# A change to a kernel

A Trainium2 kernel in raw Bass. Each change is traced through the code before it is run; then its result is given, and at the end why.

## The inputs

From the reference program:

~~~python
D_MODEL = 1024
BATCH = 1
SEQ = 512
DEPTH = 2
DEC_BATCH = 1
DEC_SEQ = 64
PAST_LEN = 256
CHUNK = 64
N_MEM = 256
HEAD_DIM = 64
SB_HEADS = 8
SB_WIDTH = SB_HEADS * HEAD_DIM
CONV_WIDTH = 256
CONV_K = 3
HG_HEADS = 4
HG_WIDTH = HG_HEADS * HEAD_DIM
MIX_WIDTH = SB_WIDTH + CONV_WIDTH + HG_WIDTH
MEM_HEADS = 4
MEM_HEAD_DIM = D_MODEL // MEM_HEADS
D_FF = 2816
Q_BLOCK = 128
N_SUBLAYERS = 4
EPS = 1e-6
F_FLOOR = 1e-30
IN_SPLITS = (SB_WIDTH,) * 3 + (CONV_WIDTH,) * 3 + (HG_WIDTH,) * 4
IN_WIDTH = sum(IN_SPLITS)
IN_OFFSETS = tuple(int(o) for o in np.cumsum(IN_SPLITS)[:-1])
kernel_name = "hybrid_stream_sb_conv_hgrn2_step"
_drawn_inputs = setup_inputs
def setup_inputs(seed: int = 0) -> dict:
    key = jax.random.key(seed)
    ks = jax.random.split(key, 32)
    f32 = jnp.float32
    def nrm(k, shape, scale=1.0):
        return jax.random.normal(k, shape, f32) * scale
    def wt(k, shape, fan_in):
        return jax.random.normal(k, shape, f32) * fan_in ** -0.5
    def gain(k, shape):
        return 1.0 + 0.01 * jax.random.normal(k, shape, f32)
    return {
        "x_prompt": nrm(ks[0], (BATCH, SEQ, D_MODEL)),
        "x_sample": nrm(ks[1], (DEC_BATCH, DEC_SEQ, D_MODEL)),
        "mem_prompt": nrm(ks[2], (BATCH, N_MEM, D_MODEL)),
        "cache_sb_k": nrm(ks[3], (DEPTH, DEC_BATCH, PAST_LEN, SB_HEADS, HEAD_DIM)),
        "cache_sb_v": nrm(ks[4], (DEPTH, DEC_BATCH, PAST_LEN, SB_HEADS, HEAD_DIM)),
        "cache_mem_k": nrm(ks[5], (DEPTH, DEC_BATCH, N_MEM, MEM_HEADS, MEM_HEAD_DIM)),
        "cache_mem_v": nrm(ks[6], (DEPTH, DEC_BATCH, N_MEM, MEM_HEADS, MEM_HEAD_DIM)),
        "state_conv": nrm(ks[7], (DEPTH, DEC_BATCH, CONV_K - 1, CONV_WIDTH)),
        "state_hgrn": nrm(ks[8], (DEPTH, DEC_BATCH, HG_HEADS, HEAD_DIM, HEAD_DIM), 0.5),
        "norm_pre": gain(ks[9], (DEPTH, N_SUBLAYERS, D_MODEL)),
        "norm_post": gain(ks[10], (DEPTH, N_SUBLAYERS, D_MODEL)),
        "ffn1_gu": wt(ks[11], (DEPTH, D_MODEL, 2 * D_FF), D_MODEL),
        "ffn1_down": wt(ks[12], (DEPTH, D_FF, D_MODEL), D_FF),
        "w_in": wt(ks[13], (DEPTH, D_MODEL, IN_WIDTH), D_MODEL),
        "conv_w": wt(ks[14], (DEPTH, CONV_K, CONV_WIDTH), CONV_K),
        "hg_lb": nrm(ks[15], (DEPTH, HG_WIDTH), 0.1),
        "hg_norm": gain(ks[16], (DEPTH, HG_WIDTH)),
        "w_out": wt(ks[17], (DEPTH, MIX_WIDTH, D_MODEL), MIX_WIDTH),
        "mem_norm": gain(ks[18], (DEPTH, D_MODEL)),
        "w_mk": wt(ks[19], (DEPTH, D_MODEL, D_MODEL), D_MODEL),
        "w_mv": wt(ks[20], (DEPTH, D_MODEL, D_MODEL), D_MODEL),
        "w_mq": wt(ks[21], (DEPTH, D_MODEL, D_MODEL), D_MODEL),
        "w_mo": wt(ks[22], (DEPTH, D_MODEL, D_MODEL), D_MODEL),
        "ffn2_gu": wt(ks[23], (DEPTH, D_MODEL, 2 * D_FF), D_MODEL),
        "ffn2_down": wt(ks[24], (DEPTH, D_FF, D_MODEL), D_FF),
    }
def setup_inputs(seed=0):
    import zlib
    import numpy as np
    out = dict(_drawn_inputs(seed))
    spreads = {}
    factors = {'norm_post': 3.597, 'hg_norm': 8.0, 'mem_norm': 4.87, 'cache_sb_k': 3.784}
    for name, (base, spread) in spreads.items():
        noise = np.random.default_rng([zlib.crc32(name.encode()), seed]).standard_normal(out[name].shape)
        drawn = base * np.exp(spread * noise) if base else spread * noise
        out[name] = __import__('jax').numpy.asarray(drawn.astype(out[name].dtype))
    for name, factor in factors.items():
        out[name] = (out[name] * factor).astype(out[name].dtype)
    return out
~~~

## The kernel

This version passes the check below. Parts that the changes do not touch are left out, as marked.

~~~python
from contextlib import ExitStack
import concourse.bass as bass
from concourse import mybir
F32 = mybir.dt.float32
F32R = mybir.dt.float32r
BF16 = mybir.dt.bfloat16
U8 = mybir.dt.uint8
ALU = mybir.AluOpType
ACT = mybir.ActivationFunctionType
AX = mybir.AxisListType
P = 128
D = 1024
DEPTH = 2
KD = D // P
SEQ, DEC, PAST, NMEM = 512, 64, 256, 256
T = SEQ + DEC
# ... lines 17 to 20 left out
SBH, HD = 8, 64
NCH = SEQ // P
# ... lines 23 to 27 left out
Q0, B0, HQ0, K0, C0, HF0, H0, HG0, V0, HI0 = 0, 4, 6, 8, 12, 14, 16, 18, 20, 24
IN_PLACE = ([Q0 + i for i in range(4)] + [K0 + i for i in range(4)] + [V0 + i for i in range(4)]
            + [B0, B0 + 1, C0, C0 + 1, H0, H0 + 1, HQ0, HQ0 + 1, HF0, HF0 + 1, HI0, HI0 + 1, HG0, HG0 + 1])
NIN = len(IN_PLACE)
PHASES = [("F1", 2 * KF, KD), ("D1", 2 * KD, KU), ("IN", NIN, KD), ("OUT", KD, KD), ("MK", KD, KD),
          ("MV", KD, KD), ("MQ", KD, KD), ("MO", KD, KD), ("F2", 2 * KF, KD), ("D2", 2 * KD, KU)]
# ... lines 34 to 39 stand in the diff
    return l * UNITS + sum(n for _, n, _ in PHASES[:names.index(phase)])
def tile_base(l, phase):
    names = [p[0] for p in PHASES]
    return l * NT + sum(TILES[n] for n in names[:names.index(phase)])
# ... lines 44 to 49 left out
def hybrid_trunk(nc, i, o):
    ctx = ExitStack()
    with ctx:
        def place(name, shape, dt, words):
            return nc.alloc_sbuf_tensor_at(name, shape, dt, offset=16512 + 4 * words)
        x = place("x", [P, KD, T], F32, 0)
        H = KD * T
        h_hi = place("h_hi", [P, KD, T], F32R, H)
        h_lo = place("h_lo", [P, KD, T], F32R, H + KD * T)
        y = place("y", [P, KD, T], F32, H + KD * T)
        G = H + 2 * KD * T
        a_hi = place("a_hi", [P, KF, T], F32R, G)
        a_lo = place("a_lo", [P, KF, T], F32R, G + KF * T)
        proj = place("proj", [P, NIN, T], F32, G)
# ... lines 64 to 66 left out
        vtok = place("vtok", [P, NCH + 1, 512], F32, g)
        itok = place("itok", [P, NCH + 1, 256], F32, g + 2560)
        kf = place("kf", [P, 2, T], F32, g + 3840)
        ot = place("ot", [P, 2, T], F32, g + 4992)
        kpast = place("kpast", [P, 4, PAST], F32, g + 6144)
        vpast = place("vpast", [P, 2, 512], F32, g + 7168)
        kpast_tok = place("kpast_tok", [P, 2, 512], F32, g + 8192)
        cu = place("cu", [P, 2, T + 4], F32, H)
        ct = place("ct", [P, 2, T], F32, H + 1160)
        ktok = place("ktok", [P, NCH + 1, 512], F32, H + 4608)
        bT = place("bT", [P, 2, T], F32, H)
        hE = place("hE", [P, 2, T], F32, H + 1152)
        hQ = place("hQ", [P, 2, T], F32, H + 2304)
        hK = place("hK", [P, 2, T], F32, H + 3456)
        sacc = place("sacc", [P, NCH * 512 + 256], F32, H + 4608)
        kotok = place("kotok", [P, NCH + 1, 256], F32, H + 6912)
# ... lines 83 to 91 stand in the diff
        mtok = place("mtok", [P, 2, D], F32, G + 9216)
        m_hi = place("m_hi", [P, KD, NMEM], F32R, G + 11264)
        m_lo = place("m_lo", [P, KD, NMEM], F32R, G + 13312)
# ... lines 95 to 98 left out
        pr = [place(f"pr{s}", [P, MH, NMEM], F32, H + 1024 * s) for s in range(2)]
        pT = place("pT", [P, 8, T], F32, H + 2048)
        mvT = place("mvT", [P, KD, NMEM], F32, G + 4608)
        xtok = place("xtok", [P, NCH + 1, D], F32, G)
# ... lines 103 to 121 left out
        identb = place("identb", [P, P], BF16, m0 + 1144)
        negb = place("negb", [P, P], BF16, m0 + 1208)
        ident, ntri, nones, ones, bones = (cst[:, n, :] for n in range(5))
# ... lines 125 to 128 left out
        mss = small[:, 21:23]
        mtk, rtok, ntk = small[:, 34:39], small[:, 39:44], small[:, 44:49]
        ebl = small[:, 24:34]
# ... lines 132 to 142 stand in the diff
        xin_l = sem("x_loaded")
        w_l = [sem(f"w_loaded{s}") for s in range(2)]
        whi_r, wlo_r = sem("w_hi_ready"), sem("w_lo_ready")
        unit_d = sem("unit_products_done")
        tile_e = sem("psum_tile_emptied")
        mkv_e = sem("memory_tile_emptied")
        sq_r, acc_r, ms_r, rs_r, mt_r, y0_r, rt_r, bc_d = (sem(n) for n in ("square_ready", "squares_added", "mean_square_ready",
                                                            "rinv_ready", "mean_squares_by_token", "root_estimated", "root_refined", "rinv_spread"))
        x_r, hi_r, lo_r, y_r = sem("x_ready"), sem("h_hi_ready"), sem("h_lo_ready"), sem("y_scaled")
        xt_d = sem("x_transposed")
        par_d, par_r = sem("gains_transposed"), sem("gains_ready")
        sg_r, ut_r, pr_r, ahi_r, alo_r = (sem(n) for n in ("silu_ready", "up_ready", "inner_ready",
                                                                 "a_hi_ready", "a_lo_ready"))
        dch, ach, pch = sem("vector_step"), sem("scalar_step"), sem("pool_step")
        cache_l, conv_l = sem("caches_loaded"), sem("conv_state_loaded")
        tp_d, tp_e = sem("token_major_done"), sem("token_major_emptied")
        kout_s = sem("k_rows_stored")
        mixst_s = sem("mix_outputs_stored")
        cu_r, cvr, cvhi = sem("conv_input_ready"), sem("conv_ready"), sem("conv_hi_ready")
        sig_r, f_r, ln_r = sem("sigmoids_ready"), sem("forget_ready"), sem("logs_ready")
        e_in, e_r, qk_r = sem("decay_exponent_ready"), sem("decay_ready"), sem("decayed_qk_ready")
        sc_d, sc_e = sem("scores_done"), sem("scores_kept")
        kk_r, kt_d, kt_e = sem("kout_ready"), sem("kout_transposed"), sem("kout_emptied")
        ho_d, ho_e, hs_d, hs_r = sem("hg_out_done"), sem("hg_out_emptied"), sem("hg_state_done"), sem("hg_state_ready")
# ... lines 167 to 175 stand in the diff
            sem(n) for n in ("cache_k_loaded", "cache_v_loaded", "cache_k_transposed", "cache_k_emptied",
                             "k_rows_done", "k_rows_emptied", "mem_k_stored", "mem_v_stored"))
        qx_r = sem("queries_ready")
        xs_d, mx_r, xe_r, pn_r, pt_d, pt_e, xa_d, xahi_r, xalo_r = (
            sem(n) for n in ("x_scores_done", "x_max_ready", "x_exp_ready", "x_probs_ready", "probs_transposed",
                             "probs_emptied", "x_attended", "x_attended_hi", "x_attended_lo"))
        yt_d, yt_e, y_s = sem("y_transposed"), sem("y_emptied"), sem("y_stored")
# ... lines 183 to 188 left out
        halves = lambda ap: ap.rearrange("p (h t) -> p h t", h=2)
        POST = {"D1": 0, "OUT": 1, "MO": 2, "D2": 3}
        NU = DEPTH * UNITS
# ... lines 192 to 204 stand in the diff
            def view(w):
                return w.rearrange("(k p) m -> p k m", p=P)
            def stream(a, n, kt, src):
# ... lines 208 to 218 left out
            for l in range(DEPTH):
                for f, (pu, pd, gu, dn) in enumerate((("F1", "D1", i["ffn1_gu"], i["ffn1_down"]),
# ... lines 221 to 231 left out
        def _(pe):
            mm = nc.tensor.matmul
# ... lines 234 to 254 left out
            def mean_square(n):
# ... lines 256 to 261 left out
                for part in parts:
                    if part is not parts[0]:
                        pe.wait_ge(sq_r, KD * (n + 1))
                    for b in range(NXA):
                        c0 = b * P if b < NCH else T - P
# ... lines 267 to 316 left out
            for l in range(DEPTH):
# ... lines 318 to 336 left out
                for kind in range(3):
                    for b in range(NXA):
                        if n >= 4:
                            pe.wait_ge(tp_e, 17 * l + n - 3)
                        c0 = b * P if b < NCH else SEQ
# ... lines 342 to 356 left out
                for lev in range(LEVELS):
# ... lines 358 to 363 left out
                    for c in range(NXA if lev < LEVELS - 1 else NCH):
                        if n >= 4:
                            pe.wait_ge(sc_e, (5 * LEVELS - 1) * l + n - 3)
                        nt, c0 = rows(c), c * P
# ... lines 368 to 383 left out
                for c in range(NXA):
                    nt, c0 = rows(c), c * P
# ... lines 386 to 391 left out
                    for h in range(4):
                        e, j = 64 * (h % 2), h // 2
                        inter = c > 0
                        m = mm(ob[e:e + 64, j * P:j * P + nt], itok[:, c, h * 64:(h + 1) * 64],
                               sacc[:, c * 512 + (2 * (h % 2) + j) * nt:c * 512 + (2 * (h % 2) + j + 1) * nt], start=True, stop=not inter)
                        if inter:
                            m = mm(ob[e:e + 64, j * P:j * P + nt], st[e:e + 64, j, :], hQ[e:e + 64, j, c0:c0 + nt],
# ... lines 399 to 402 left out
                    for h in range(4):
                        e, j = 64 * (h % 2), h // 2
                        m = mm(sbk[e:e + 64, j * 64:(j + 1) * 64], kotok[0:nt, c, h * 64:(h + 1) * 64],
# ... lines 406 to 408 left out
                for j in range(2):
                    for h in range(2):
                        m = mm(PX[j][:, h, 0:HT], bones, hE[:, j, h * HT:(h + 1) * HT], start=True, stop=True)
                m.then_inc(oms_d, 1)
                pe.wait_ge(hgo_r, l + 1)
# ... lines 414 to 486 stand in the diff
                pn = 4 * l + 1
                pe.wait_ge(avhi_r, NJ * (l + 1))
                pe.wait_ge(avlo_r, NJ * (l + 1))
# ... lines 490 to 496 left out
                for n in range(4):
                    if n >= 2:
                        pe.wait_ge(mlo_r, 4 * l + n - 1)
                    for q in range(2):
                        for b in range(2):
                            m = nc.tensor.transpose(BK[2 + n % 2][:, (2 * q + b) * P:(2 * q + b + 1) * P],
# ... lines 503 to 549 left out
                def x_scores(b):
                    nt, c0 = rows(b), b * P
# ... lines 552 to 575 left out
                for n in range(8):
# ... lines 577 to 579 left out
                    for grp in range(2):
                        v = mv_p if grp == 0 else mv_s
                        c0, nt = (0, SEQ) if grp == 0 else (SEQ, DEC)
# ... lines 583 to 606 left out
        def _(act):
            A = nc.scalar.activation
            chain = [0]
            def link(ins):
                chain[0] += 1
                ins.then_inc(ach, 1)
                act.wait_ge(ach, chain[0])
# ... lines 614 to 622 left out
            def square_to(n, k):
# ... lines 624 to 628 left out
                if c >= 2:
                    n2, k2 = (c - 2) // (KD - 1), (c - 2) % (KD - 1) + 1
# ... lines 631 to 687 left out
            for l in range(DEPTH):
# ... lines 689 to 697 left out
                for n in range(17):
# ... lines 699 to 704 left out
                    else:
                        q = 2 * (n - 15)
                        A(kpast[:, q:q + 2, :], BK[n % 4].rearrange("p (q t) -> p q t", q=2), ACT.Copy).then_inc(tp_e, 1)
# ... lines 708 to 713 left out
                A(kf[:, :, :], hf, ACT.Sigmoid, scale=-1.0).then_inc(sig_r, 1)
                A(bT[:, :, :], hf, ACT.Sigmoid).then_inc(sig_r, 1)
                act.wait_ge(f_r, l + 1)
                A(hE[:, :, :], bT[:, :, :], ACT.Ln).then_inc(ln_r, 1)
                A(hQ[:, :, :], hK[:, :, :], ACT.Ln, scale=1.0 / LN_SPLIT).then_inc(ln_r, 1)
                for lev in range(1, LEVELS + 2):
# ... lines 720 to 723 left out
                    if lev < LEVELS:
                        link(A(hE[:, :, :], hE[:, :, :], ACT.Abs))
                        A(hE[:, :, :], hE[:, :, :], ACT.Exp, scale=-1.0).then_inc(e_r, 1)
                    elif lev == LEVELS:
                        A(hE[:, :, :], bT[:, :, :], ACT.Exp).then_inc(e_r, 1)
                    else:
                        A(hE[:, :, :], hE[:, :, :], ACT.Exp, scale=-1.0).then_inc(e_r, 1)
                for c in range(NXA):
                    act.wait_ge(kt_d, NXA * l + c + 1)
                    A(kotok[0:rows(c), c, :], BK[c % 4][0:rows(c), 0:256], ACT.Copy).then_inc(kt_e, 1)
                for c in range(NXA):
                    act.wait_ge(ho_d, NXA * l + c + 1)
                    A(ot[:, :, c * P:c * P + rows(c)], BK[4 + c % 2][:, 0:256].rearrange("p (j t) -> p j t", j=2)[:, :, 0:rows(c)],
# ... lines 737 to 742 left out
                for j in range(2):
                    A(halves(hQ[:, j, :]), PX[j][:, :, 0:HT], ACT.Sqrt, scale=1.0 / HD, bias=eps).then_inc(ors_r, 1)
                act.wait_ge(kt_d, NXA * (l + 1))
                A(hK[:, :, :], proj[:, HG0:HG0 + 2, :], ACT.Silu).then_inc(ors_r, 1)
# ... lines 747 to 789 stand in the diff
                    else:
# ... lines 791 to 801 stand in the diff
                for b in range(2):
                    A(mk_s[:, 4 * b:4 * b + 4, :].rearrange("p k n -> p (k n)"), mtok[:, b, :], ACT.Square,
                      accum_out=mss[:, b:b + 1]).then_inc(mss_r, 1)
                act.wait_ge(mss_r, 2 * (l + 1))
                A(mss, mss, ACT.Sqrt, scale=1.0 / D, bias=eps).then_inc(mrs_r, 1)
# ... lines 807 to 812 left out
                for n in range(4):
                    act.wait_ge(mt_d, 4 * l + n + 1)
                    for q in range(2):
                        ins = A(m_hi[:, 2 * n + q, :], BK[2 + n % 2][:, q * 256:(q + 1) * 256], ACT.Copy, scale=gmem(l, 2 * n + q))
                    ins.then_inc(mhi_r, 1)
                a = unit_base(l, "MK")
                for m in range(2 * KD):
# ... lines 820 to 823 left out
                    if m < KD:
                        A(mk_p[:, m, :], PL[s][:, 0, 0:NMEM], ACT.Copy).then_inc(mkv_e, 1)
                    else:
                        A(mvT[:, m - KD, :], PL[s][:, 0, 0:NMEM], ACT.Copy).then_inc(mkv_e, 1)
# ... lines 828 to 833 left out
                for n in range(4):
                    act.wait_ge(ck_d, 4 * l + n + 1)
                    A(mk_s[:, 2 * n:2 * n + 2, :], BK[2 + n % 2].rearrange("p (q t) -> p q t", q=2), ACT.Copy).then_inc(ck_e, 1)
                for n in range(8):
                    act.wait_ge(kr_d, 8 * l + n + 1)
                    A((mtok if n < 4 else mv_p)[:, n // 2 % 2, (n % 2) * 512:(n % 2 + 1) * 512], BK[2 + n % 2], ACT.Copy).then_inc(kr_e, 1)
                def x_exp(b):
                    nt, c0 = rows(b), 4 * (b % 2)
                    act.wait_ge(mx_r, NXA * l + b + 1)
                    for h in range(MH):
                        A(pr[b % 2][0:nt, h, :], PL[b % 2][0:nt, h // 2, (h % 2) * NMEM:(h % 2 + 1) * NMEM], ACT.Exp,
                          scale=1.0 / 16.0, bias=mx[0:nt, c0 + h:c0 + h + 1], accum_out=rsum[0:nt, c0 + h:c0 + h + 1]).then_inc(xe_r, 1)
# ... lines 846 to 879 left out
        def _(v):
            TT, TS, STT = nc.vector.tensor_tensor, nc.vector.tensor_scalar, nc.vector.scalar_tensor_tensor
            chain = [0]
            def link(ins):
                chain[0] += 1
                ins.then_inc(dch, 1)
                v.wait_ge(dch, chain[0])
# ... lines 887 to 913 left out
            def ffn(l, pu, pd, pn, f):
                a = unit_base(l, pu)
                def pair(r, words, norm=False):
# ... lines 917 to 928 left out
                    o1 = "p (o t) -> p o t"
# ... lines 930 to 970 left out
            for l in range(DEPTH):
# ... lines 972 to 1013 left out
                for c in range(2):
                    for b in range(NXA):
                        c0, n = b * P, rows(b)
# ... lines 1017 to 1032 left out
                for lev in range(1, LEVELS):
# ... lines 1034 to 1038 left out
                    else:
                        for c in range(2):
                            bb = bT[:, c, 0:SEQ].rearrange("p (n w) -> p n w", w=w)
                            ins = TT(hE[:, c, 0:SEQ].rearrange("p (n w) -> p n w", w=w), bb,
                                     bb[:, :, w // 2 - 1:w // 2].broadcast_to([P, NCH, w]), ALU.subtract)
                            link(ins) if c == 0 else ins.then_inc(e_in, 1)
# ... lines 1045 to 1047 left out
                    TT(hK[:, :, :], k_, hE[:, :, :], ALU.mult).then_inc(qk_r, 1)
# ... lines 1049 to 1056 left out
                for c in range(2):
                    bb = bT[:, c, 0:SEQ].rearrange("p (n w) -> p n w", w=P)
                    link(TT(hE[:, c, 0:SEQ].rearrange("p (n w) -> p n w", w=P), bb, bb[:, :, P - 1:P].broadcast_to([P, NCH, P]), ALU.subtract))
                    ins = TS(hE[:, c, SEQ:T], bT[:, c, SEQ:T], bT[:, c, T - 1:T], None, ALU.subtract)
                    link(ins) if c == 0 else ins.then_inc(e_in, 1)
                v.wait_ge(e_r, ec + LEVELS + 1)
                TT(hK[:, :, :], k_, hE[:, :, :], ALU.mult).then_inc(kk_r, 1)
                v.wait_ge(kk_r, l + 1)
                v.wait_ge(s0_l, 16 * (l + 1))
                for c in range(NXA):
                    v.wait_ge(hs_d, NXA * l + c + 1)
                    sbk = BK[6 + c % 2]
                    if c == 0:
                        nc.vector.tensor_copy(st_p[:, :, :], sbk[:, 0:P].rearrange("p (j t) -> p j t", j=2)).then_inc(hs_r, 1)
                    else:
                        st = st_p if c < NCH else st_s
                        v.wait_ge(ho_d, NXA * l + c + 1)
                        link(STT(st[:, 0, :], st[:, 0, :], ebl[:, c:c + 1], sbk[:, 0:64], ALU.mult, ALU.add))
                        STT(st[:, 1, :], st[:, 1, :], ebl[:, 5 + c:6 + c], sbk[:, 64:128], ALU.mult, ALU.add).then_inc(hs_r, 1)
# ... lines 1076 to 1078 left out
                for c in range(2):
                    link(STT(ot[:, c, :], ot[:, c, :], gh(l, c), hQ[:, c, :], ALU.mult, ALU.mult))
                v.wait_ge(hst_s, 32 * (l + 1))
                TT(ot[:, :, :], ot[:, :, :], hK[:, :, :], ALU.mult).then_inc(hgo_r, 1)
                v.wait_ge(hghi, l + 1)
# ... lines 1084 to 1104 stand in the diff
                        TT(mix_lo[r_, 0:4, SEQ:T], bk[r_, 0:256].rearrange("p (q t) -> p q t", q=4), f32(mix_hi[r_, 0:4, SEQ:T]),
                           ALU.subtract).then_inc(avlo_r, 1)
                    else:
# ... lines 1108 to 1117 stand in the diff
                link(nc.vector.reciprocal(mss, mss))
                for b in range(2):
                    ins = TS(mtok[:, b, :], mtok[:, b, :], mss[:, b:b + 1], None, ALU.mult)
                    link(ins) if b == 0 else ins.then_inc(mn_r, 1)
# ... lines 1122 to 1125 left out
                for n_ in range(4):
                    v.wait_ge(mhi_r, 4 * l + n_ + 1)
                    for q in range(2):
                        k = 2 * n_ + q
                        ins = STT(m_lo[:, k, :], BK[2 + n_ % 2][:, q * 256:(q + 1) * 256], gmem(l, k), f32(m_hi[:, k, :]), ALU.mult, ALU.subtract)
                    ins.then_inc(mlo_r, 1)
# ... lines 1132 to 1140 left out
                for m in range(KD):
# ... lines 1142 to 1144 left out
                    TT(halves(qx[:, m, :]), PL[m % 2][:, :, 0:HT], halves(rinv[:, :]), ALU.mult).then_inc(tile_e, 1)
                def x_max(b):
                    nt, c0 = rows(b), 4 * (b % 2)
# ... lines 1148 to 1150 left out
                    TS(mx[0:nt, c0:c0 + 4], mx[0:nt, c0:c0 + 4], -1.0 / 16.0, None, ALU.mult).then_inc(mx_r, 1)
                def x_norm(b):
                    nt, c0 = rows(b), 4 * (b % 2)
                    v.wait_ge(xe_r, 4 * (NXA * l + b + 1))
                    link(nc.vector.reciprocal(rrec[0:nt, c0:c0 + 4], rsum[0:nt, c0:c0 + 4]))
                    for h in range(MH):
                        TS(pr[b % 2][0:nt, h, :], pr[b % 2][0:nt, h, :], rrec[0:nt, c0 + h:c0 + h + 1], None, ALU.mult).then_inc(pn_r, 1)
# ... lines 1158 to 1184 left out
        def _(pool):
            def add_squares(n):
                for k in range(1, KD - n % 2):
# ... lines 1188 to 1191 left out
                    nc.gpsimd.tensor_tensor(acc[:, :], acc[:, :], sq[:, c % 2, :], ALU.add).then_inc(acc_r, 1)
# ... lines 1193 to 1201 left out
            dma(xtok[:, 0:NCH, :], i["x_prompt"][0].rearrange("(b p) d -> p b d", p=P)).then_inc(xin_l, 16)
            dma(xtok[0:DEC, NCH, :], i["x_sample"][0]).then_inc(xin_l, 16)
            add_squares(0)
            for l in range(DEPTH):
# ... lines 1206 to 1211 left out
                for c in range(2):
                    with nc.allow_non_contiguous_dma(reason="two rows of the convolution's state, feature-major"):
                        dma(cu[:, c, SEQ + 2:SEQ + 4], i["state_conv"][l, 0][:, c * P:(c + 1) * P].rearrange("r p -> p r")).then_inc(conv_l, 16)
                pool.wait_ge(tp_e, 17 * l + NXA)
                dma(o["sb_k_p"][l, 0].rearrange("(b p) h d -> p b (h d)", p=P), ktok[:, 0:NCH, :]).then_inc(kout_s, 16)
                dma(o["sb_k_s"][l, 0].rearrange("p h d -> p (h d)"), ktok[0:DEC, NCH, :]).then_inc(kout_s, 16)
                pool.wait_ge(tp_e, 17 * l + 2 * NXA)
                dma(o["sb_v_p"][l, 0].rearrange("(b p) h d -> p b (h d)", p=P), vtok[:, 0:NCH, :]).then_inc(y_s, 16)
                dma(o["sb_v_s"][l, 0].rearrange("p h d -> p (h d)"), vtok[0:DEC, NCH, :]).then_inc(y_s, 16)
                pool.wait_ge(cu_r, 2 * (l + 1))
                for c in range(2):
                    with nc.allow_non_contiguous_dma(reason="two rows of the convolution's state, feature-major"):
                        dma(o["conv_p"][l, 0][:, c * P:(c + 1) * P].rearrange("r p -> p r"), cu[:, c, SEQ:SEQ + 2]).then_inc(mixst_s, 16)
                        dma(o["conv_s"][l, 0][:, c * P:(c + 1) * P].rearrange("r p -> p r"), cu[:, c, T + 2:T + 4]).then_inc(mixst_s, 16)
                dma(st_s[:, :, :], i["state_hgrn"][l, 0].rearrange("(j e) k v -> (e k) j v", j=2)).then_inc(s0_l, 16)
# ... lines 1227 to 1249 stand in the diff
                pool.wait_ge(y_s, 48 * l + 32)
                dma(mtok[:, :, :], i["mem_prompt"][0].rearrange("(b p) d -> p b d", p=P)).then_inc(mem_l, 16)
                dma(mv_s[:, :, :], i["cache_mem_v"][l, 0].rearrange("(b p) h d -> p b (h d)", p=P)).then_inc(cv_l, 16)
# ... lines 1253 to 1267 left out
            dma(o["y_p"][0].rearrange("(b p) d -> p b d", p=P), xtok[:, 0:NCH, :]).then_inc(y_s, 16)
            dma(o["y_s"][0], xtok[0:DEC, NCH, :]).then_inc(y_s, 16)
# ... lines 1270 to 1290 left out
def kernel(**inputs):
# ... lines 1292 to 1296 left out
    arrays, ins, outs = {}, {}, {}
    given = {name: _np.ascontiguousarray(inputs[name]) for name in _INS}
    given["cf"], given["lm"] = constants()
    for name, a in given.items():
        arrays[f"in_{name}_dram"] = a
        ins[name] = nc.dram_tensor(f"in_{name}_dram", a.shape, _mybir.dt.from_np(a.dtype), kind="ExternalInput").ap()
    for n, (name, shape) in enumerate(_OUTS):
        outs[name] = nc.dram_tensor(f"out_{n}_dram", shape, _mybir.dt.from_np(_np.dtype("float32")), kind="ExternalOutput").ap()
# ... lines 1305 to 1307 left out
~~~

## The check

Each version is built for the chip and then run in the instruction-level simulator with its race detector on. The run must end, and the outputs must be finite and agree with the reference within bounds. A version can fail by a data race, a semaphore race, a deadlock, NaN or inf, wrong values, a read of memory that it has not written, or a refusal by the build. The simulator fills memory that was never written with NaN and refuses most reads of bytes that still belong to an earlier tile. The race detector takes semaphore waits and drains, with what follows from them, as order. Queue order serves between TensorE's matmuls and transposes, except in the row-tile case below; on another engine it does not order a compute instruction's write after an earlier compute instruction's read, whatever the distance. It also counts as data races, when nothing orders them, two engines on one PSUM bank and 32-partition quadrant, reads included; two matmuls from different row tiles of one tiling mode into one bank and quadrant; and two Pool instructions in which different Q7 cores both read or both write the same 16 partitions, the cores being counted from each operand's start partition. A wait on an engine's compute instruction covers its earlier compute instructions. Most reads of SBUF or PSUM bytes last written under another tensor's name are refused, padding included.

## Change 1, to the kernel above

~~~diff
--- before.py
+++ after.py
@@ -34,6 +34,9 @@
 UNITS = sum(n for _, n, _ in PHASES)
 TILES = {"F1": 2 * KF, "D1": KD, "IN": NIN, "OUT": KD, "MK": 0, "MV": 0, "MQ": KD, "MO": KD, "F2": 2 * KF, "D2": KD}
 NT = sum(TILES.values())
+Z_OFF = [0, SEQ, 2 * SEQ, 2 * SEQ - P]
+ZW = 2 * SEQ + 2 * P
+SW = SBH // 2 * DEC
 LEVELS = 8
 def unit_base(l, phase):
     names = [p[0] for p in PHASES]
@@ -83,9 +86,8 @@
         st_p = place("st_p", [P, 2, HD], F32, H + 8192)
         st_s = place("st_s", [P, 2, HD], F32, H + 8320)
         ones_w = place("ones_w", [P, P], F32, H + 8448)
-        at_a = [place(f"at_a{s}", [P, 1536], F32, H + 4608 * s) for s in range(2)]
-        at_s = [place(f"at_s{s}", [P, 1536], F32, H + 4608 * s + 1536) for s in range(2)]
-        at_w = [place(f"at_w{s}", [P, 1536], F32, H + 4608 * s + 3072) for s in range(2)]
+        at_a, at_s, at_w, at_c = ([place(f"at_{n}{s}", [P, w], F32, H + 4480 * s + w0) for s in range(2)]
+                                  for n, w, w0 in (("a", ZW, 0), ("s", ZW, ZW), ("w", ZW, 2 * ZW), ("c", 640, 3 * ZW)))
         qx = place("qx", [P, KD, T], F32, G)
         xo_hi = place("xo_hi", [P, KD, T], F32R, G)
         xo_lo = place("xo_lo", [P, KD, T], F32R, G + 4608)
@@ -132,11 +134,12 @@
         mx = small[:, 49:57]
         rsum = small[:, 57:65]
         rrec = small[:, 65:73]
-        PL = [ctx.enter_context(nc.psum_tensor(f"PL{s}", [P, 2, 512], F32)) for s in range(2)]
-        PX = [ctx.enter_context(nc.psum_tensor(f"PX{s}", [P, 2, 512], F32)) for s in range(2)]
-        BK = [PX[0][:, 0, :], PX[0][:, 1, :], PX[1][:, 0, :], PX[1][:, 1, :],
-              PL[0][:, 0, :], PL[0][:, 1, :], PL[1][:, 0, :], PL[1][:, 1, :]]
-        PAIR = [PX[0], PX[1], PL[0], PL[1]]
+        PS = ctx.enter_context(nc.psum_tensor("PS", [P, 8, 512], F32))
+        BK = [PS[:, n, :] for n in range(8)]
+        PX = [PS[:, 2 * n:2 * n + 2, :] for n in range(2)]
+        PL = [PS[:, 4 + 2 * n:6 + 2 * n, :] for n in range(2)]
+        PAIR = PX + PL
+        SET = [PS[:, 3 * n:3 * n + 3, :].rearrange("p b t -> p (b t)") for n in range(2)]
         def sem(name):
             return ctx.enter_context(nc.semaphore(name))
         cst_l = sem("cst_loaded")
@@ -167,9 +170,9 @@
         s0_l, hst_s = sem("hg_state_loaded"), sem("hg_state_stored")
         osq_r, oms_d, ors_r, hgo_r, hghi = (sem(n) for n in ("o_square_ready", "o_mean_done", "o_root_ready", "o_gated", "o_hi_ready"))
         mixlo_r = sem("mix_lo_ready")
-        z_d, l_r, sp_r, spm_r, r_d, wx_r, wm_r, av_d, avhi_r, avlo_r = (
-            sem(n) for n in ("z_done", "log1p_ready", "softplus_ready", "softplus_masked", "rest_done", "weights_ready",
-                             "weights_masked", "attended", "attended_hi", "attended_lo"))
+        z_d, l_r, sp_r, sum_r, r_d, wx_r, av_d, avhi_r, avlo_r = (
+            sem(n) for n in ("z_done", "log1p_ready", "softplus_ready", "later_tiles_summed", "rest_done", "weights_ready",
+                             "attended", "attended_hi", "attended_lo"))
         mem_l, mss_r, mrs_r, mn_r, mt_d, mhi_r, mlo_r = (
             sem(n) for n in ("mem_loaded", "mem_squares", "mem_root", "mem_normed", "mem_transposed", "m_hi_ready", "m_lo_ready"))
         ck_l, cv_l, ck_d, ck_e, kr_d, kr_e, kr_s, mv_s_sem = (
@@ -192,13 +195,6 @@
         NXA = NCH + 1
         rows = lambda b: P if b < NCH else DEC
         NJ = 2 + SBH
-        tiles_of = lambda job: 3 if job < 2 else NCH
-        Z_BASE = [sum(tiles_of(n) for n in range(job)) for job in range(NJ + 1)]
-        NZT = Z_BASE[NJ]
-        M_END = [sum(1 if n < 2 else NCH for n in range(job + 1)) for job in range(NJ)]
-        NMASK = M_END[-1]
-        SW = SBH // 2 * DEC
-        W_OFF = [0, 512, 896, 1152]
         block = ctx.enter_context(nc.Block())
         @block.sync
         def _(sp):
@@ -414,73 +410,81 @@
                 pe.wait_ge(hs_r, NXA * (l + 1))
                 pe.wait_ge(ho_e, NXA * (l + 1))
                 def scores(job):
-                    bk = BK[4 * (job % 2):4 * (job % 2) + 4]
+                    z = SET[job % 2]
+                    if job >= 2:
+                        pe.wait_ge(wx_r, NJ * l + job - 1)
+                    if job < 2:
+                        e = 64 * job
+                        for j in range(3):
+                            nk = P if j < 2 else DEC
+                            for h in range(job, SBH, 2):
+                                ks = (kpast[e:e + 64, h // 2, j * P:(j + 1) * P] if j < 2
+                                      else proj[e:e + 64, K0 + h // 2, SEQ:T])
+                                c0 = j * SW + h // 2 * DEC
+                                mm(z[0:nk, c0:c0 + DEC], ks, proj[e:e + 64, Q0 + h // 2, SEQ:T],
+                                   start=(h == job and j != 1), stop=True, skip_group_check=True)
+                        for q in range(SBH // 2):
+                            m = mm(z[0:DEC, 2 * SW + q * DEC:2 * SW + (q + 1) * DEC], identb[e:e + 64, e:e + 64], negb[e:e + 64, e:e + 64],
+                                   start=False, stop=True, skip_group_check=True)
+                    else:
+                        h = job - 2
+                        e = 64 * (h % 2)
+                        for j in range(NCH):
+                            mm(z[:, Z_OFF[j]:Z_OFF[j] + SEQ - j * P], proj[e:e + 64, K0 + h // 2, j * P:(j + 1) * P],
+                               proj[e:e + 64, Q0 + h // 2, j * P:SEQ], start=(j < 3), stop=True, skip_group_check=True)
+                        for j in range(NCH):
+                            m = mm(z[:, Z_OFF[j]:Z_OFF[j] + P], identb[:, :], negb[:, :], start=False, stop=True, skip_group_check=True)
+                    m.then_inc(z_d, 1)
+                def rest(job):
+                    z, s, c = SET[job % 2], at_s[job % 2], at_c[job % 2]
+                    pe.wait_ge(sp_r, NJ * l + job + 1)
+                    if job < 2:
+                        for j in range(3):
+                            nk = P if j < 2 else DEC
+                            m = mm(z[0:nk, j * SW:(j + 1) * SW], ntri[0:nk, 0:nk], s[0:nk, j * SW:(j + 1) * SW], start=False, stop=True,
+                               skip_group_check=True)
+                            for j2 in range(j + 1, 3):
+                                n2 = P if j2 < 2 else DEC
+                                m = mm(z[0:nk, j * SW:(j + 1) * SW], nones[0:n2, 0:nk], s[0:n2, j2 * SW:(j2 + 1) * SW], start=False,
+                                       stop=True, skip_group_check=True)
+                    else:
+                        for j in range(NCH):
+                            c0, n_ = Z_OFF[j], SEQ - j * P
+                            mm(z[:, c0:c0 + n_], ntri, s[:, c0:c0 + n_], start=False, stop=True, skip_group_check=True)
+                        pe.wait_ge(sum_r, SBH * l + job - 1)
+                        for j, later in ((2, s[:, Z_OFF[3]:Z_OFF[3] + P]), (1, c[:, 0:256]), (0, c[:, 256:640])):
+                            m = mm(z[:, Z_OFF[j] + P:Z_OFF[j] + SEQ - j * P], nones, later, start=False, stop=True, skip_group_check=True)
+                    m.then_inc(r_d, 1)
+                def attend(job):
+                    bk, w = BK[6 + job % 2], at_w[job % 2]
+                    pe.wait_ge(wx_r, NJ * l + job + 1)
                     if job >= 2:
                         pe.wait_ge(avhi_r, NJ * l + job - 1)
                         pe.wait_ge(avlo_r, NJ * l + job - 1)
-                    if job < 2:
-                        for j in range(3):
-                            nk = P if j < 2 else DEC
-                            for h in range(job, SBH, 2):
-                                e = 64 * (h % 2)
-                                ks = (kpast[e:e + 64, h // 2, j * P:(j + 1) * P] if j < 2
-                                      else proj[e:e + 64, K0 + h // 2, SEQ:T])
-                                m = mm(bk[j][0:nk, h // 2 * DEC:(h // 2 + 1) * DEC], ks, proj[e:e + 64, Q0 + h // 2, SEQ:T],
-                                       start=(h == job), stop=True, skip_group_check=True)
-                            m.then_inc(z_d, 1)
-                    else:
-                        h = job - 2
-                        e = 64 * (h % 2)
-                        for j in range(NCH):
-                            m = mm(bk[j][:, 0:SEQ - j * P], proj[e:e + 64, K0 + h // 2, j * P:(j + 1) * P],
-                                   proj[e:e + 64, Q0 + h // 2, j * P:SEQ], start=True, stop=True, skip_group_check=True)
-                            m.then_inc(z_d, 1)
-                def rest(job):
-                    bk = BK[4 * (job % 2):4 * (job % 2) + 4]
-                    s = at_s[job % 2]
-                    pe.wait_ge(spm_r, NMASK * l + M_END[job])
-                    nj = tiles_of(job)
-                    for j in reversed(range(nj)):
-                        if job < 2:
-                            nk = P if j < 2 else DEC
-                            m = mm(bk[j][0:nk, 0:SW], ntri[0:nk, 0:nk], s[0:nk, j * 512:j * 512 + SW], start=False, stop=True,
-                                   skip_group_check=True)
-                            for j2 in range(j + 1, 3):
-                                n2 = P if j2 < 2 else DEC
-                                m = mm(bk[j][0:nk, 0:SW], nones[0:n2, 0:nk], s[0:n2, j2 * 512:j2 * 512 + SW], start=False,
-                                       stop=True, skip_group_check=True)
-                        else:
-                            m = mm(bk[j][:, 0:SEQ - j * P], ntri, s[:, W_OFF[j]:W_OFF[j] + SEQ - j * P], start=False,
-                                   stop=True, skip_group_check=True)
-                            for j2 in range(j + 1, nj):
-                                m = mm(bk[j][:, (j2 - j) * P:SEQ - j * P], nones, s[:, W_OFF[j2]:W_OFF[j2] + SEQ - j2 * P],
-                                       start=False, stop=True, skip_group_check=True)
-                        m.then_inc(r_d, 1)
-                def attend(job):
-                    bk = BK[4 * (job % 2) + 3]
-                    w = at_w[job % 2]
-                    pe.wait_ge(wm_r, NMASK * l + M_END[job])
                     if job < 2:
                         for h in range(job, SBH, 2):
                             e = 64 * (h % 2)
                             for j in range(3):
                                 nk = P if j < 2 else DEC
                                 vv = (vpast[:, j, h * 64:(h + 1) * 64] if j < 2 else vtok[0:DEC, NCH, h * 64:(h + 1) * 64])
-                                m = mm(bk[e:e + 64, (h // 2) * 64:(h // 2 + 1) * 64], vv,
-                                       w[0:nk, j * 512 + h // 2 * DEC:j * 512 + (h // 2 + 1) * DEC], start=(j == 0), stop=(j == 2))
+                                c0 = j * SW + h // 2 * DEC
+                                m = mm(bk[e:e + 64, (h // 2) * 64:(h // 2 + 1) * 64], vv, w[0:nk, c0:c0 + DEC],
+                                       start=(j == 0), stop=(j == 2))
                     else:
                         h = job - 2
                         e = 64 * (h % 2)
                         for j in range(NCH):
                             m = mm(bk[e:e + 64, j * P:SEQ], vtok[:, j, h * 64:(h + 1) * 64],
-                                   w[:, W_OFF[j]:W_OFF[j] + SEQ - j * P], start=(j == 0), stop=(j == NCH - 1),
+                                   w[:, Z_OFF[j]:Z_OFF[j] + SEQ - j * P], start=(j == 0), stop=(j == NCH - 1),
                                    skip_group_check=True)
                     m.then_inc(av_d, 1)
                 scores(0)
                 scores(1)
-                for job in range(NJ):
-                    rest(job)
-                    attend(job)
+                for job in range(NJ + 1):
+                    if job < NJ:
+                        rest(job)
+                    if job:
+                        attend(job - 1)
                     if job + 2 < NJ:
                         scores(job + 2)
                 a, t = unit_base(l, "OUT"), tile_base(l, "OUT")
@@ -747,43 +751,30 @@
                 act.wait_ge(hgo_r, l + 1)
                 A(mix_hi[:, 6:8, :], ot[:, :, :], ACT.Copy).then_inc(hghi, 1)
                 def front(job):
-                    bk = BK[4 * (job % 2):4 * (job % 2) + 4]
-                    a_ = at_a[job % 2]
-                    zb = NZT * l + Z_BASE[job]
-                    if job < 2:
+                    z, a_ = SET[job % 2], at_a[job % 2]
+                    act.wait_ge(z_d, NJ * l + job + 1)
+                    if job == 0:
                         act.wait_ge(hgo_r, l + 1)
                         act.wait_ge(hghi, l + 1)
                         act.wait_ge(mixlo_r, 4 * (l + 1))
-                        for j in range(3):
-                            act.wait_ge(z_d, zb + j + 1)
-                            nk = P if j < 2 else DEC
-                            link(A(a_[0:nk, j * 512:j * 512 + SW], bk[j][0:nk, 0:SW], ACT.Abs))
-                        full = a_[:, 0:1024].rearrange("p (j n) -> p j n", j=2)[:, :, 0:SW]
-                        own = a_[0:DEC, 1024:1024 + SW]
-                        link(A(full, full, ACT.Exp, scale=-1.0))
-                        link(A(own, own, ACT.Exp, scale=-1.0))
-                        A(full, full, ACT.Ln, bias=1.0).then_inc(l_r, 1)
-                        A(own, own, ACT.Ln, bias=1.0).then_inc(l_r, 1)
-                    else:
-                        for j in range(NCH):
-                            act.wait_ge(z_d, zb + j + 1)
-                            link(A(a_[:, W_OFF[j]:W_OFF[j] + SEQ - j * P], bk[j][:, 0:SEQ - j * P], ACT.Abs))
-                        link(A(a_[:, 0:1280], a_[:, 0:1280], ACT.Exp, scale=-1.0))
-                        A(a_[:, 0:1280], a_[:, 0:1280], ACT.Ln, bias=1.0).then_inc(l_r, 2)
+                    for r_, c0, c1 in ((P, 0, 2 * SW), (DEC, 2 * SW, 3 * SW)) if job < 2 else ((P, 0, ZW),):
+                        part = a_[0:r_, c0:c1]
+                        link(A(part, z[0:r_, c0:c1], ACT.Abs))
+                        link(A(part, part, ACT.Exp, scale=-1.0))
+                        ins = A(part, part, ACT.Ln, bias=1.0)
+                    ins.then_inc(l_r, 1)
                 def back(job):
-                    bk = BK[4 * (job % 2):4 * (job % 2) + 4]
-                    w = at_w[job % 2]
-                    rb = NZT * l + Z_BASE[job]
-                    nj = tiles_of(job)
-                    for n, j in enumerate(reversed(range(nj))):
-                        act.wait_ge(r_d, rb + n + 1)
-                        if job < 2:
-                            nk = P if j < 2 else DEC
-                            A(w[0:nk, j * 512:j * 512 + SW], bk[j][0:nk, 0:SW], ACT.Exp).then_inc(wx_r, 1)
-                        else:
-                            A(w[:, W_OFF[j]:W_OFF[j] + SEQ - j * P], bk[j][:, 0:SEQ - j * P], ACT.Exp).then_inc(wx_r, 1)
+                    z, w = SET[job % 2], at_w[job % 2]
+                    act.wait_ge(r_d, NJ * l + job + 1)
+                    if job >= 2:
+                        act.wait_ge(av_d, NJ * l + job - 1)
+                    if job < 2:
+                        A(w[:, 0:2 * SW], z[:, 0:2 * SW], ACT.Exp)
+                        A(w[0:DEC, 2 * SW:3 * SW], z[0:DEC, 2 * SW:3 * SW], ACT.Exp).then_inc(wx_r, 1)
+                    else:
+                        A(w[:, :], z[:, 0:ZW], ACT.Exp).then_inc(wx_r, 1)
                 def evac(job):
-                    bk = BK[4 * (job % 2) + 3]
+                    bk = BK[6 + job % 2]
                     act.wait_ge(av_d, NJ * l + job + 1)
                     if job < 2:
                         A(mix_hi[64 * job:64 * job + 64, 0:4, SEQ:T], bk[64 * job:64 * job + 64, 0:256].rearrange("p (q t) -> p q t", q=4), ACT.Copy).then_inc(avhi_r, 1)
@@ -791,11 +782,14 @@
                         e, p_ = 64 * (job % 2), (job - 2) // 2
                         A(mix_hi[e:e + 64, p_, 0:SEQ], bk[e:e + 64, :], ACT.Copy).then_inc(avhi_r, 1)
                 front(0)
-                for job in range(NJ):
-                    if job + 1 < NJ:
-                        front(job + 1)
-                    back(job)
-                    evac(job)
+                front(1)
+                for job in range(NJ + 1):
+                    if job < NJ:
+                        back(job)
+                    if job:
+                        evac(job - 1)
+                    if job + 2 < NJ:
+                        front(job + 2)
                 a = unit_base(l, "OUT")
                 pn = 4 * l + 1
                 act.wait_ge(mem_l, 16 * (l + 1))
@@ -1084,21 +1078,24 @@
                 for c in range(2):
                     TT(mix_lo[:, 6 + c, :], ot[:, c, :], f32(mix_hi[:, 6 + c, :]), ALU.subtract).then_inc(mixlo_r, 1)
                 def softplus(job):
-                    bk = BK[4 * (job % 2):4 * (job % 2) + 4]
-                    a_, s_ = at_a[job % 2], at_s[job % 2]
-                    v.wait_ge(l_r, 2 * NJ * l + 2 * job + 2)
+                    z, a_, s_, c_ = SET[job % 2], at_a[job % 2], at_s[job % 2], at_c[job % 2]
+                    v.wait_ge(l_r, NJ * l + job + 1)
                     if job >= 2:
-                        v.wait_ge(wx_r, NZT * l + Z_BASE[job - 1])
-                    for j in range(tiles_of(job)):
-                        if job < 2:
-                            nk = P if j < 2 else DEC
-                            STT(s_[0:nk, j * 512:j * 512 + SW], bk[j][0:nk, 0:SW], 0.0, a_[0:nk, j * 512:j * 512 + SW],
-                                ALU.max, ALU.add).then_inc(sp_r, 1)
-                        else:
-                            c0, n_ = W_OFF[j], SEQ - j * P
-                            STT(s_[:, c0:c0 + n_], bk[j][:, 0:n_], 0.0, a_[:, c0:c0 + n_], ALU.max, ALU.add).then_inc(sp_r, 1)
+                        v.wait_ge(r_d, NJ * l + job - 1)
+                    if job < 2:
+                        STT(s_[:, 0:2 * SW], z[:, 0:2 * SW], 0.0, a_[:, 0:2 * SW], ALU.max, ALU.add)
+                        own = slice(2 * SW, 3 * SW)
+                        STT(s_[0:DEC, own], z[0:DEC, own], 0.0, a_[0:DEC, own], ALU.max, ALU.add).then_inc(sp_r, 1)
+                        return
+                    STT(s_[:, :], z[:, 0:ZW], 0.0, a_[:, :], ALU.max, ALU.add).then_inc(sp_r, 1)
+                    v.wait_ge(sp_r, NJ * l + job + 1)
+                    o1, o2, o3 = Z_OFF[1], Z_OFF[2], Z_OFF[3]
+                    nc.vector.tensor_copy(c_[:, 0:P], s_[:, o2:o2 + P])
+                    nc.vector.tensor_copy(c_[:, 256:384], s_[:, o1:o1 + P])
+                    link(TT(c_[:, P:256], s_[:, o2 + P:o2 + 256], s_[:, o3:o3 + P], ALU.add))
+                    TT(c_[:, 384:640], s_[:, o1 + P:o1 + 384], c_[:, 0:256], ALU.add).then_inc(sum_r, 1)
                 def evac(job):
-                    bk = BK[4 * (job % 2) + 3]
+                    bk = BK[6 + job % 2]
                     v.wait_ge(avhi_r, NJ * l + job + 1)
                     if job < 2:
                         r_ = slice(64 * job, 64 * job + 64)
@@ -1108,10 +1105,12 @@
                         e, p_ = 64 * (job % 2), (job - 2) // 2
                         TT(mix_lo[e:e + 64, p_, 0:SEQ], bk[e:e + 64, :], f32(mix_hi[e:e + 64, p_, 0:SEQ]), ALU.subtract).then_inc(avlo_r, 1)
                 softplus(0)
-                for job in range(NJ):
-                    if job + 1 < NJ:
-                        softplus(job + 1)
-                    evac(job)
+                softplus(1)
+                for job in range(NJ + 1):
+                    if job:
+                        evac(job - 1)
+                    if job + 2 < NJ:
+                        softplus(job + 2)
                 pn = 4 * l + 1
                 a = unit_base(l, "OUT")
                 v.wait_ge(mrs_r, l + 1)
@@ -1227,23 +1226,6 @@
                 pool.wait_ge(hs_r, NXA * (l + 1))
                 dma(o["hg_p"][l, 0].rearrange("(j e) k v -> (e k) j v", j=2), st_p[:, :, :]).then_inc(hst_s, 16)
                 dma(o["hg_s"][l, 0].rearrange("(j e) k v -> (e k) j v", j=2), st_s[:, :, :]).then_inc(hst_s, 16)
-                def mask(buf, job, done):
-                    if job < 2:
-                        ap = buf[0:DEC, 1024:1024 + SW].rearrange("p (h t) -> p h t", t=DEC)
-                        nc.gpsimd.affine_select(out=ap, in_=ap, compare_op=ALU.is_gt, fill=0.0, base=0,
-                                                pattern=[[0, SBH // 2], [1, DEC]], channel_multiplier=-1).then_inc(done, 1)
-                        return
-                    for c in W_OFF:
-                        nc.gpsimd.affine_select(out=buf[:, c:c + P], in_=buf[:, c:c + P], compare_op=ALU.is_gt, fill=0.0,
-                                                base=0, pattern=[[1, P]], channel_multiplier=-1).then_inc(done, 1)
-                for job in range(NJ):
-                    pool.wait_ge(sp_r, NZT * l + Z_BASE[job + 1])
-                    mask(at_s[job % 2], job, spm_r)
-                    if job:
-                        pool.wait_ge(wx_r, NZT * l + Z_BASE[job])
-                        mask(at_w[(job - 1) % 2], job - 1, wm_r)
-                pool.wait_ge(wx_r, NZT * (l + 1))
-                mask(at_w[1], NJ - 1, wm_r)
                 pool.wait_ge(avlo_r, NJ * (l + 1))
                 pool.wait_ge(avhi_r, NJ * (l + 1))
                 pool.wait_ge(mixlo_r, 4 * (l + 1))
~~~

### Trace

1. Hunks in order.
- Constants: `Z_OFF = [0, 512, 1024, 896]`, `ZW` = 1280, `SW` = 256.
- Placement: `at_a/s/w/c` at H + 4480·s, offsets 0, 1280, 2560, 3840.
- PSUM: one tensor `PS` of 8 banks; `BK`, `PX`, `PL`, `PAIR` become views; `SET[0]` is banks 0-2, `SET[1]` banks 3-5.
- Semaphores: `spm_r`, `wm_r` go, `sum_r` comes; old counting tables go.
- PE: `scores`, `rest`, `attend` rewritten, with masks by `identb`/`negb` and attend in banks 6 and 7.
- ACT: `front`, `back`, `evac`. Vector: `softplus` with sums in `at_c`, and `evac`. Pool: `mask` removed.

2. Space. KD·T = 4608, G = H + 9216. Set 1 ends at H + 8960, below G. `PS` is 8 × 2 KiB per partition, all of PSUM, replacing the four pairs with the same bank numbers. The views index as before.

3. Do matmul outputs stay in a bank? For job ≥ 2, tile 0 takes columns 0-511, tile 1 512-895, tile 3 896-1023, tile 2 1024-1279: banks 0, 1, 1, 2 of the set. The later-tile outputs 128-511, 640-895 and 1152-1279 also stay inside. Base 1536 of `SET[1]` is a bank boundary.

4. Does a shared bank lose a partial sum? `start=(j < 3)`: tile 1 clears bank 1, then tile 3 with start False finds bits clear at 896-1023 and overwrites. The Trainium skill's PSUM page gives that rule. For job < 2, `start=(h == job and j != 1)`: j = 0 clears bank 0 on 128 partitions, j = 1 at 256-511 overwrites, j = 2 clears bank 1 on partitions 0-63 and its later heads overwrite clear columns. Masks and `rest` then add on set bits. Stale bits play no part.

5. Row tiles. Set 0 scores use rows 0-63, set 1 rows 64-127, since job and head share parity; the job 1 mask `identb[64:128, 64:128]` keeps rows 64-127. `rest(1)` uses K = 64 at row 0 on banks 3 and 4. Is that unordered against scores(1)? `sp_r` follows `l_r`, which follows `z_d`, so it is ordered. `scores(3)` follows `wx_r` ≥ 2, which follows `r_d`. Attend uses rows 0-63 or all 128 only.

6. Mask meaning. The product is `negb[m, n]`, added at each diagonal block. A large finite negative gives abs large, exp 0, ln 0, max 0, so s = 0 and the weight exp is 0, replacing both pool masks. A strict pattern restricted to a 64×64 diagonal block is the same pattern. The lines that fill `identb` and `negb` are left out; both names are placed already in the passing version. Their values and strictness are not printed.

7. Later sums. c[0:128] = s2 block 0; c[128:256] = s2 block 1 + s3; c[256:384] = s1 block 0; c[384:640] = s1 blocks 1-2 + c[0:256]. Tile 1 needs s2 and s3 at query blocks 2 and 3: matches c[0:256]. Tile 0 needs s1, s1+s2, s1+s2+s3: matches c[256:640]. The read of c[0:256] follows `link(TT(...))`, covering the earlier copies. The reads of `s_` follow `v.wait_ge(sp_r, NJ * l + job + 1)`.

8. Counts per layer: `z_d`, `l_r`, `sp_r`, `r_d`, `wx_r`, `av_d` each gain 10; `sum_r` gains 8, and `rest(2)` waits 8l + 1, `rest(9)` 8l + 8. `ins.then_inc(l_r, 1)` is outside the part loop, once per job. All agree.

9. Reuse of buffers two jobs on. `z`: scores(job) waits `wx_r` of job-2, and rest(job-2) already waited `sp_r`, so ACT and Vector reads are done. `a_`: front(job) waits `z_d`, after that same `sp_r`. `s_`, `c_`: softplus(job) waits `r_d` of job-2, which followed `sum_r`, so Vector's own reads are covered too. `w`: back(job) waits `av_d` ≥ job-1, attend(job-2). Banks 6/7: attend waits `avhi_r` and `avlo_r` ≥ job-1. Each holds at job 2, 5 and 9.

10. Cycle? PE: scores 0, 1; rest 0, scores 2; rest 1, attend 0, scores 3; rest 2, attend 1, scores 4. ACT: front 0, 1; back 0, front 2; back 1, evac 0, front 3. Vector: softplus 0, 1, 2; evac 0, softplus 3. scores(2) needs back(0), which needs rest(0). front(2) needs scores(2). scores(3) needs back(1), issued after front(2), available. evac(0) needs attend(0), ahead of scores(3) on PE. softplus(3) needs front(3), then rest(3) follows. In iteration 5, scores(7) needs back(5), which needs rest(5) and attend(3), both earlier. At trip 10 only attend(9) and evac(9) remain. No cycle.

11. Bank conflicts: ACT and Vector on one set are separated by `l_r` and `r_d`; banks 6/7 by `avhi_r`. Entry: PE has waited `hgo_r`, `hs_r`, `ho_e`, which cover the PX square roots and banks 4-7. Exit: OUT waits `avhi_r` and `avlo_r` for all jobs, covering reads of `SET[1]`.

12. Moved overlays. `at_a1` now begins at H + 4480, over the last 128 words of `hK` (H + 3456 to 4608). Is `hK` still being read? Its reader increments `hgo_r`; front(0) waits it and front(1) follows on ACT. `at_c0` also covers `hK`: Vector waited `hghi`, itself after `hgo_r`. `at_w1` (7040-8320) covers `kotok` and `st_p`: PE reads precede `z_d`, and the store precedes `hgo_r` through `hst_s`. `at_c1` covers `st_s` likewise, and `ones_w`, whose users are left out; its first overwrite is job 3, as with the old `at_w1`.

13. Unwritten reads? Job ≥ 2 fills all 1280 columns before `z[:, 0:ZW]`. Job < 2 reads 0-511 on 128 partitions and 512-767 on 64, exactly what is written; `attend` slices match. The fused instructions have at most one PSUM input.

14. Pool's remaining waits on `avlo_r`/`avhi_r` still guard the `mtok` load over `proj`, and no printed line waits on a removed semaphore.

15. Forecast: no fault found. The riskiest new access is `at_a1` over the tail of `hK`, closed by `act.wait_ge(hgo_r, l + 1)` in front(0). The residual doubt is the unprinted fill of `negb` and how the builder takes the one large `PS`.

Verdict before the run: it passes the check (chance of passing: 85 in 100).

### Result

The version passed the check.

## Why change 1 passed

A near version failed with a data race:

~~~text
PsumBankConflict: PSUM bank conflict (core 0): Activation READ(PS) and the earlier PE WRITE(PS) both use PSUM bank 1, partitions 0-31, and nothing orders them: the earlier instruction is PE instruction #4815 and engine Activation is only synchronized with PE instructions through #4814.
Prior Instruction I-2683 :  PE Matmult out=[dt.float32@PS_set+512:[[4096, 64], [1, 256]]] in=[dt.float32@at_s0_79_set+512:[[1280, 64], [1, 256]], dt.float32@cst_112_set+128:[[640, 64], [1, 64]]] start_tensor_calc=False stop_tensor_calc=True tile_size=(64, 64) tile_position=(0, 0) 
[cut]
~~~

From that version to this one:

~~~diff
--- before.py
+++ after.py
@@ -442,5 +442,5 @@
                         for j in range(3):
                             nk = P if j < 2 else DEC
-                            mm(z[0:nk, j * SW:(j + 1) * SW], ntri[0:nk, 0:nk], s[0:nk, j * SW:(j + 1) * SW], start=False, stop=True,
+                            m = mm(z[0:nk, j * SW:(j + 1) * SW], ntri[0:nk, 0:nk], s[0:nk, j * SW:(j + 1) * SW], start=False, stop=True,
                                skip_group_check=True)
                             for j2 in range(j + 1, 3):
~~~

In `rest`, for `job < 2`, the last trip is j = 2. There `range(j + 1, 3)` is empty, so the `ntri` product into z[0:64, 512:768] is the final matmul. The passing version writes `m = mm(z[0:nk, j * SW:(j + 1) * SW], ntri[0:nk, 0:nk], ...`, so `m.then_inc(r_d, 1)` sits on that final product.

In the near version that product is not assigned. `m` still holds j = 1's `nones` product, the matmul issued just before, and `r_d` rises one instruction early. The message fits: the write covers `PS+512`, 64 partitions by 256 columns, and reads `at_s0` at +512. It is PE #4815, while Activation is synchronized only through #4814. The reader is likely `A(w[0:DEC, 2 * SW:3 * SW], z[0:DEC, 2 * SW:3 * SW], ACT.Exp)` in `back(0)`, since the first Exp covers only columns 0-511, bank 0.

The deciding rule comes from the check and the message: a wait on an engine's compute instruction covers its compute instructions up to the one that increments, and no later. The Trainium skill's PSUM page likewise wants the increment on the producing matmul. For `job >= 2` the last product, tile 0's `nones`, is assigned to `m`.

On a chip. No chip run of this version is shown, and a pass in the simulator leaves that open.

The trace in hindsight. The forecast was right, but no step asked which matmul carries `r_d`. Step 8 only counted increments. Step 11's "separated by `l_r` and `r_d`" is about ACT against Vector and holds, since every product of `rest` follows the `sp_r` wait, but no step set ACT's read in `back` against the last product of `rest`.

Step 9 is false in "which followed `sum_r`", said to hold at job 2: `rest(0)` takes the `job < 2` branch and has no `sum_r` wait. Nothing breaks, as jobs 0 and 1 leave `c_` unused.

Step 2's "the same bank numbers" is shown only for the indices of `BK` and `PAIR`: the old code allocated `PL` before `PX`.

Step 6 rested on the unprinted fill of `negb`, step 12 on unprinted users of `ones_w`. The pass settles both for this check, and the builder's handling of `PS`.

To carry over. When several per-tile increments are merged into one `m.then_inc` after nested loops, take the last trip with its inner loop possibly empty, and check that `m` is the last matmul that those loops issue.
